# A change to a kernel

A Trainium2 kernel in raw Bass. Each change is traced through the code before it is run; then its result is given, and at the end why.

## The inputs

From the reference program:

~~~python
D_MODEL = 1024
BATCH = 1
SEQ = 128
DEPTH = 1
DEC_BATCH = 1
DEC_SEQ = 256
PAST_LEN = 128
GRID_W = 64
D_MIX = D_MODEL
D_RNN = D_MIX // 2
D_FOURIER = D_MIX - D_RNN
RNN_HEADS = 8
RNN_HEAD_DIM = D_RNN // RNN_HEADS
CONV_W = 4
CONV_LEFT = 2
RG_C = 8.0
FOURIER_GROUPS = 4
FOURIER_GROUP_DIM = D_FOURIER // FOURIER_GROUPS
D_IN = 2 * D_RNN + D_FOURIER
N_GROUPS = 4
EXPERTS_PER_GROUP = 4
N_EXPERTS = N_GROUPS * EXPERTS_PER_GROUP
TOP_K = 2
D_EXPERT = D_MODEL // 2
ALPHA = (2.0 * DEPTH) ** 0.25
BETA = (8.0 * DEPTH) ** -0.25
LN_EPS = 1e-5
N_MOD = 6
kernel_name = "hybrid_rglru_fnet_hmoe_flow_step"
~~~

The reference program's inputs, by name, type and shape:

~~~text
x_prompt: float32 [1, 128, 1024]
x_sample: float32 [1, 256, 1024]
state_rglru: float32 [1, 1, 2, 512]
c: float32 [1, 1024]
c_ctx: float32 [1024]
ln_in_g: float32 [1024]
ln_in_b: float32 [1024]
w_ada: float32 [1, 1024, 6144]
b_ada: float32 [1, 6144]
w_in: float32 [1, 1024, 1536]
conv_w: float32 [1, 4, 512]
conv_b: float32 [1, 512]
rg_wa: float32 [1, 2, 8, 64, 64]
rg_ba: float32 [1, 2, 512]
rg_wi: float32 [1, 2, 8, 64, 64]
rg_bi: float32 [1, 2, 512]
rg_lam: float32 [1, 2, 512]
fn_w: float32 [1, 4, 128, 128]
fn_b: float32 [1, 512]
w_out: float32 [1, 1024, 1024]
ln1_g: float32 [1, 1024]
ln1_b: float32 [1, 1024]
router_g_w: float32 [1, 1024, 4]
router_g_b: float32 [1, 4]
router_e_w: float32 [1, 1024, 16]
router_e_b: float32 [1, 16]
ex_w_gate: float32 [1, 16, 1024, 512]
ex_w_up: float32 [1, 16, 1024, 512]
ex_w_down: float32 [1, 16, 512, 1024]
ln2_g: float32 [1, 1024]
ln2_b: float32 [1, 1024]
~~~

## The kernel

This version passes the check below. Parts that the changes do not touch are left out, as marked.

~~~python
from contextlib import ExitStack
import numpy as np
import concourse.bass as bass
from concourse import mybir
F32 = mybir.dt.float32
F32R = mybir.dt.float32r
BF16 = mybir.dt.bfloat16
I32 = mybir.dt.int32
ALU = mybir.AluOpType
ACT = mybir.ActivationFunctionType
AX = mybir.AxisListType
P = 128
D = 1024
KD = D // P
# ... lines 15 to 17 left out
NT = TOK // P
# ... lines 19 to 21 left out
NE = 16
NG = 4
EPG = NE // NG
FE = D // 2
KF = FE // P
GRID_W = 64
ALPHA = 2.0 ** 0.25
LN_EPS = 1e-5
W = SEQ + 3 + LAT + 1
TC = [0, SEQ + 3, SEQ + 3 + P]
SEG = [(0, SEQ), (SEQ + 3, LAT)]
SEGC = [(0, SEQ), (SEQ, LAT)]
XW = W + 3
UNIT = 4096
RING = 6
SLOTS = 7
NP1 = 17
HALF = P // 2
CAP = P
PASSES = TOK // CAP
NSLOT = 2 * TOK
HS = NSLOT // 2
XCOL = NSLOT + CAP
# ... lines 45 to 51 stand in the diff
C_COD4 = C_COD16 + 16
C_SUM = C_COD4 + 4
C_ROW = C_SUM + NG + NE
C_SEG = C_ROW + 4
C_IOTA = C_SEG + 3 * NE
NCONST = C_IOTA + NSLOT
F_CH, F_CTX, F_LAT = 0, 256, 512
F_TRI = F_LAT + 2 * 512
NDFT = F_TRI + 2 * P
A_C, A_CTX, A_BADA, A_LNG, A_LNB, A_CW, A_CB, A_L1G, A_L1B, NA = 0, 8, 16, 64, 72, 80, 96, 100, 108, 116
B_BA, B_BI, B_LAM, B_ST, B_FB, NB = 0, 8, 16, 24, 32, 36
SH1, SC1, G1, SH2, SC2, G2 = range(6)
def constants():
    c = np.zeros((P, NCONST), np.float32)
    c[:, C_ID:C_ID + P] = np.eye(P)
    c[:, C_IOTA:C_IOTA + NSLOT] = np.arange(NSLOT)
    c[:, C_COD16:C_COD16 + NE] = NE - np.arange(NE)
    c[:, C_COD4:C_COD4 + NG] = NG - np.arange(NG)
    c[:, C_ROW] = np.arange(P) % HALF
    for pb in range(PASSES):
# ... lines 72 to 89 left out
    freqs = (1.0 / (10000.0 ** (np.arange(q, dtype=np.float32) / q))).astype(np.float32)
    k = np.arange(GRID_W, dtype=np.float32)[:, None] * freqs[None]
    pos = np.concatenate([np.sin(k), np.cos(k)], axis=-1).astype(np.float32)
    return c, f, pos
def build(nc, t):
    ctx = ExitStack()
    with ctx:
        def sem(name):
            return ctx.enter_context(nc.semaphore(name))
        def at(name, off, shape, dt=F32):
            return nc.alloc_sbuf_tensor_at(name, shape, dt, offset=off)
        base = (nc._sbuf_addr_for_side("left") + 31) // 32 * 32
        RB = UNIT * 4
        ring = [at(f"ring{s}", base + s * RB, [P, UNIT]) for s in range(RING)]
        o = base + RING * RB
        xn = at("xn", o, [P, NT, D])
        o += NT * D * 4
        place = [o]
        def keep(name, shape, dt=F32):
            n = int(np.prod(shape[1:])) * (2 if dt == BF16 else 4)
# ... lines 110 to 123 stand in the diff
        cmod = keep("cmod", [P, 2, KD, 2])
        bga = keep("bga", [P, 16])
        slotd = at("slotd", place[0], [P, 2, NT])
        ab = at("ab", place[0] + 32, [P, 2])
        spl = keep("spl", [P, 6, 8])
        stat = keep("stat", [P, NT, 16])
        selq = keep("selq", [P, 4], F32R)
        stin = keep("stin", [P, 16])
        small = keep("small", [P, 8])
        pw = keep("pw", [P, 2, NT])
        wk = keep("wk", [P, 2, NT])
        comb = keep("comb", [P, NT, NE])
        totoff = keep("totoff", [P, 2, NE])
        io = keep("io", [P, 1 + PASSES, NE])
        cnt = keep("cnt", [P, 1 + NE + PASSES * NE], I32)
        rowid = keep("rowid", [P, 2, NT], I32)
        wr = keep("wr", [P, KD, 32])
        rb = keep("rb", [P, NG + NE])
        lg = keep("lg", [P, NT, NG + NE])
        router0 = place[0]
        rt = keep("rt", [P, 8, NT, NE])
        oh5 = at("oh5", router0, [P, NT, NG + NE])
        mark5 = at("mark5", router0 + 256, [P, NT, NG + NE])
        top5 = at("top5", router0 + 512, [P, 2, NT, 5])
        stq = at("stq", place[0], [P, 24])
        rs = keep("rs", [P, 12, NT])
        seltmp = at("seltmp", router0, [P, TOK])
        A0 = place[0]
        bg1 = at("bg1", A0 + 10240, [P, D])
        g1p = at("g1p", A0 + 14336, [P, 2, 512], F32R)
        lgT = at("lgT", A0, [P, TOK])
        tmp2 = at("tmp2", A0 + 10240, [P, 2, D])
        h2T = at("h2T", A0 + 18432, [P, KD, TOK])
        h2H = at("h2H", A0 + 30720, [P, NT, D], F32R)
        h2L = at("h2L", A0 + 43008, [P, NT, D], F32R)
        B0 = A0 + 39296
        rows0 = A0 + 55680
        end = rows0 + 8 * D * 4
        assert end <= base + nc.sbuf_bytes_remaining
        sel = at("sel", A0, [P, NT, NSLOT], F32R)
        Prow = at("Prow", A0 + 9216, [P, 2, TOK])
# ... lines 165 to 170 stand in the diff
        hid = at("hid", A0 + 36864, [P, FE])
        hTs = at("hTs", A0 + 38912, [P, KF, CAP])
        selT = [at("selT0", A0 + 40960, [P, TOK], F32R), at("selT1", A0 + 70016, [P, TOK], F32R)]
        y12 = at("y12", A0 + 43008, [P, NT, D])
# ... lines 175 to 180 stand in the diff
        ring.append(at("ring6", rows0 + 4 * D * 4, [P, UNIT]))
        g2r = at("g2r", rows0 + 4 * D * 4, [P, 2, D])
        ln2 = at("ln2", rows0 + 6 * D * 4, [P, 2, D])
        hT = at("hT", B0, [P, KD, W])
        mixT = at("mixT", B0 + 6272, [P, CR, TOK])
        rtmp = at("rtmp", B0 + KD * W * 4, [P, 2, W])
        assert KD * W * 4 + 2 * W * 4 <= RB and 6272 + CR * TOK * 4 <= KD * W * 4 and B0 + RB == rows0
        o = B0 + RB
        gr = at("gr", o, [P, CR, W]); o += CR * W * 4
        xf = at("xf", o, [P, FG, W]); o += FG * W * 4
        Z = at("Z", o, [P, 2, NT, 2 * P]); o += 2 * NT * 2 * P * 4
        mixed = at("mixed", o, [P, FG, 2, P]); o += 2 * P * 4
        fnw = at("fnw", o, [P, FG, P]); o += FG * P * 4
        dft = at("dft", o, [P, NDFT]); o += NDFT * 4
        hfb = at("hfb", o, [P, 2, W]); o += 2 * W * 4
        assert o <= end
        rows = at("rows", rows0, [P, 4, D])
        o = A0
        gtmp = at("gtmp", o, [P, 3, 4, W])
        pos = at("pos", o, [P, NT, D // 2])
        o += max(3 * 4 * W * 4, 2 * D * 4)
        xc = at("xc", o, [P, CR, W]); o += CR * W * 4
        xpad = at("xpad", o, [P, CR, XW + 1]); o += CR * (XW + 1) * 4
        lnin = at("lnin", A0, [P, 2, D])
        yfs = at("yfs", o, [P, CR, TOK])
        wbd = at("wbd", o, [P, 16, P]); o += 16 * P * 4
        assert o <= B0, (o, B0)
        rowA = at("rowA", B0 + 2 * RB, [P, P])
        rowB = at("rowB", B0 + 2 * RB + P * 4, [P, P])
        PS = ctx.enter_context(nc.psum_tensor("PS", [P, 8, 512], F32))
        s = {n: sem(n) for n in (
            "const_in iota_in rowA_in rowB_in lnin_in wbd_in smallw_in ln1_in ln2_in rtr_in cols_ps "
            "cols_sb cond_done zeroed ln_xhat xT_ps xT_sb mrow_sb modT_ps mod_sb h_done win_ps win_sb "
            "conv_done gate_ps gate_act rec_v mult_done q_done ta_done sq_done scan_done gelu_t gelu_th "
            "gelu_done yr_done mixed_ps mixed_sb z_ps z_sb f_ps yf_sb g1p_done row_ps row_sb mix_ps x1n "
            "x1_done mod2_done xh_ps ev_act ev_dve h2b_ps x1T_sb x1b_ps h2hi h2lo h2T_sb bg1_in part_ps lgT_sb lg_ps assign_done gap_done rank_ps route_done "
            "pos_pool p1_used state_done st_ps st_row st_out tri_done dve_step act_step pool_step "
            "pw_done selA_done sel_done prow_ps prow_sb disp_ps disp_sb tail0 io_done comb_done "
            "unit_used xs_ready sg_done silu_done hid_done ht_ps hts_done yh_done yl_done selA2 selT_done "
# ... lines 220 to 226 stand in the diff
        ring_in = [sem(f"ring_in{k}") for k in range(SLOTS)]
        def unit3(buf, n=512):
            return buf[:, :].rearrange("p (k n) -> p k n", n=n)
        def need(eng, name, value):
            if isinstance(value, int) and value <= 0:
                return
            eng.wait_ge(s[name], value)
        def p1_loaded(eng, u):
# ... lines 235 to 241 stand in the diff
        wout = t["w_out"][0].rearrange("(k p) n -> p k n", p=P)
        p1_units = ([(ada, SH1 * D), (ada, SC1 * D), (win, 0), (ada, SH1 * D + 512), (ada, SC1 * D + 512)]
                    + [(win, 1024), (win, 512)]
                    + [(ada, G1 * D), (ada, G1 * D + 512), (ada, SH2 * D), (ada, SH2 * D + 512),
                       (wout, 0), (ada, G2 * D + 512), (ada, SC2 * D), (ada, SC2 * D + 512),
                       (wout, 512), (ada, G2 * D)])
        WIN_UNIT = [2, 5, 6]
        CONSUMED = [0, 1, 3, 4, 2, 7, 8, 5, 9, 10, 6, 13, 14, 11, 15, 16, 12]
        ISSUED = [0, 1, 2, 3, 4, 5, 6, 7, 9, 10, 8, 13, 14, 11, 15, 16, 12]
        WOUT_UNIT = [11, 15]
        PIECES = [[(0, 0, 512), (1, 512, 512)], [(2, 0, 512), (3, 512, 512)], [(4, 0, 512), (5, 512, 256), (1, 768, 256)]]
        def consumed(u):
            return CONSUMED.index(u) + 1
        GATE_WITHIN = {5: 1, 6: 3, 7: 4, 8: 6}
        GATE_AFTER = {4: 0, 5: 2, 7: 5, 8: 7}
        ADA = [(SH1, 0), (SC1, 0), (SH1, 1), (SC1, 1), (G1, 0), (G1, 1), (SH2, 0), (SH2, 1), (SC2, 0), (SC2, 1),
               (G2, 0), (G2, 1)]
        ADA_UNIT = [0, 1, 3, 4, 7, 8, 9, 10, 13, 14, 16, 12]
        GA, GB, GG1, GD, GE = range(5)
# ... lines 261 to 286 left out
        def used(eng, v):
            need(eng, "unit_used", v + 1)
        def tokens_of(eng, e):
            return eng.value_load(cnt[0:1, 1 + e:2 + e], min_val=0, max_val=TOK)
        def fork(eng, n, few, many):
            with eng.If(n > HALF):
# ... lines 293 to 297 left out
        def overflow(eng, most, body, before=None, after=None):
# ... lines 299 to 327 left out
        def _(sp):
            for i in range(NT):
                tokens = t["x_prompt"][0] if i == 0 else t["x_sample"][0, (i - 1) * P:i * P]
                sp.dma_start(xn[:, i, :], tokens).then_inc(x_in[i], 16)
                for h in range(2):
                    src = t["pos"][2 * (i - 1) + h].partition_broadcast(HALF) if i else t["pos"]
                    sp.dma_start(pos[HALF * h:HALF * (h + 1), i, :], src).then_inc(pos_in[i], 16)
            for u in ISSUED:
                src, c0 = p1_units[u]
                if u >= RING:
                    sp.wait_ge(s["p1_used"], consumed(u - RING))
                dst, k0 = unit3(ring[(u + 1) % RING]), 0
                if u in half_in:
                    k0 = KD // 2
                    sp.dma_start(dst[:, 0:k0, :], src[:, 0:k0, c0:c0 + 512]).then_inc(half_in[u], 16)
                sp.dma_start(dst[:, k0:, :], src[:, k0:, c0:c0 + 512]).then_inc(ring_in[(u + 1) % RING], 16)
                if u == 6:
                    sp.wait_ge(s["zeroed"], 1)
                    for gi, n in enumerate(("rg_wa", "rg_wi")):
# ... lines 347 to 351 left out
                if u == 8:
                    sp.dma_start(cst[:, C_IOTA:], t["const"][:, C_IOTA:]).then_inc(s["iota_in"], 16)
            for v, e, j in [order[v] for v in (2, 3, RING, 0, 4, 5, 1)] + order[SLOTS:]:
# ... lines 355 to 363 left out
                if v == 1:
                    sp.dma_start(slot_rows[:, :], t["empty"].partition_broadcast(EMPTY + 16)).then_inc(s["empty_in"], 16)
            sp.wait_ge(s["unit_used"], NU - SLOTS + 1)
            for r, n in enumerate(("ln2_g", "ln2_b")):
# ... lines 368 to 370 left out
            def again(k, pb, e):
                sp.wait_ge(s["ov_acc"], k * NT + 1)
                for j in range(3):
                    w = experts[j][:, bass.ds(e, 1)]
# ... lines 375 to 378 left out
            for i in range(NT):
                dst = t["y_prompt"][0] if i == 0 else t["y_sample"][0, (i - 1) * P:i * P]
                for n, (c0, w_) in enumerate(((0, D),) if i < NT - 1 else ((0, 512), (512, 512))):
                    sp.wait_ge(s["fin_done"], i + n + 1)
                    sp.dma_start(dst[:, c0:c0 + w_], y12[:, i, c0:c0 + w_]).then_inc(s["out_done"], 16)
            sp.wait_ge(s["out_done"], 16 * (NT + 1))
        @block.scalar
        def _(act):
            n_step = [0]
            def root(n):
                i = n % NT
                act.wait_ge(s["var_done"], n + 1)
                act.activation(stat[:, i, 13:14], stat[:, i, 13:14], ACT.Sqrt).then_inc(s["root_done"], 1)
# ... lines 392 to 396 left out
            act.dma_start(cst[:, 0:C_IOTA], t["const"][:, 0:C_IOTA]).then_inc(s["const_in"], 16)
            act.dma_start(rowB[0:NB, :], t["colsB"]).then_inc(s["rowB_in"], 16)
            def decay():
                act.wait_ge(s["cols_sb"], 1)
                for q, c0 in enumerate((A_CTX, A_C)):
# ... lines 402 to 406 left out
            def ada_rows(g):
# ... lines 408 to 412 left out
                act.copy(mrow[:, :], PS[:, SUM_BANK[g], :]).then_inc(s["mrow_sb"], 1)
            def x_cols(i):
                if i == 0:
                    act.wait_ge(s["zeroed"], 3)
                for hf in range(2):
                    act.wait_ge(s["xT_ps"], 2 * i + hf + 1)
                    act.copy(hT[:, 4 * hf:4 * hf + 4, TC[i]:TC[i] + P],
# ... lines 420 to 459 left out
            for w in range(12):
                if w == 10:
                    act.wait_ge(s["state_done"], 8)
                    for r, n in enumerate(("ln_in_g", "ln_in_b")):
# ... lines 464 to 467 left out
                if w == 4:
                    act.wait_ge(s["mixed_ps"], 1)
                    for h in range(2):
                        last = act.copy(mixed[:, :, h, :], PS[:, 6 + h, :].rearrange("p (g j) -> p g j", j=P))
# ... lines 472 to 481 left out
                src = PS[:, w % 4, 0:W]
                if w < 4:
                    act.copy(xpad[:, c, 2:2 + W], src).then_inc(s["win_sb"], 1)
                elif w < 8:
                    act.copy(xf[:, c, :], src).then_inc(s["win_sb"], 1)
                else:
                    act.copy(gr[:, c, :], src).then_inc(s["win_sb"], 1)
# ... lines 489 to 492 left out
                if w >= 8:
                    act.wait_ge(s["z_ps"], c + 1)
                    act.copy(Z[:, c % 2, 0:2, :], PS[:, 6, :].rearrange("p (i n) -> p i n", n=256))
                    act.copy(Z[:, c % 2, 2, :], PS[:, 7, 0:256]).then_inc(s["z_sb"], 1)
# ... lines 497 to 499 left out
            act.copy(tri_ones[:, :, :], dft[:, F_TRI:].rearrange("p (a n) -> p a n", n=P)).then_inc(s["tri_done"], 1)
            act.wait_ge(s["yr_done"], CR)
            for k, n in enumerate(("ln1_g", "ln1_b")):
# ... lines 503 to 515 left out
            def h2_high(i):
                act.wait_ge(s["h2b_ps"], i + 1)
                act.copy(by_chunk(h2H[:, i, :]), by_row(token_ps(i))).then_inc(s["h2hi"], 1)
# ... lines 519 to 534 left out
            act.copy(lgT[:, 0:2 * P], PS[:, 0, 0:2 * P]).then_inc(s["lgT_sb"], 1)
# ... lines 536 to 540 left out
            act.wait_ge(s["x1b_ps"], 1)
            act.copy(xn[:, NT - 1, :], PS[:, 4:6, :].rearrange("p a n -> p (a n)")).then_inc(s["x1_done"], 1)
            ada_rows(GE)
            def x_out(n):
                h, k = n // KD, n % KD
                act.wait_ge(s["disp_ps"], n + 1)
                dst = (xTa if k < KD // 2 else xTb)[:, k % (KD // 2), h * HS:(h + 1) * HS]
                act.copy(dst, PS[:, 4 + n % 4, 0:HS]).then_inc(s["disp_sb"], 1)
            act.wait_ge(s["x1n"], NT + 1)
            for n in range(2 * KD):
                if n == KD // 2:
                    act.wait_ge(s["prow_ps"], 1)
                    act.copy(Prow[:, :, :], PS[:, 0:2, 0:TOK]).then_inc(s["prow_sb"], 1)
                    act.wait_ge(s["x1_done"], NT)
                x_out(n)
                if n == KD + 1:
                    act.wait_ge(s["gap_done"], 1)
                    act.activation(mark5[:, :, 2 * NG:3 * NG], mark5[:, :, NG:2 * NG], ACT.Exp).then_inc(s["pos_pool"], 1)
                    act.activation(rs[:, 9, :], rs[:, 8, :], ACT.Exp).then_inc(s["pos_pool"], 1)
            act.wait_ge(s["route_done"], 1)
# ... lines 561 to 583 stand in the diff
                off = offs[e] = act.value_load(cnt[0:1, 1 + NE + e:2 + NE + e], min_val=0, max_val=NSLOT)
                dst = xs[e % 2]
                if e == 1:
                    act.wait_ge(s["disp_sb"], 2 * KD)
                    act.wait_ge(s["sel_done"], 2 * NT)
                    act.wait_ge(s["tail0"], 1)
                if e >= 3:
                    used(act, unit(e - 2, 1))
                def few():
                    act.copy(dst[:, 0:KD // 2, 0:HALF], xTa[:, :, bass.ds(off, HALF)])
                    act.copy(dst[:, KD // 2:, 0:HALF], xTb[:, :, bass.ds(off, HALF)]).then_inc(s["xs_ready"], 1)
                def many():
                    act.copy(dst[:, 0:KD // 2, :], xTa[:, :, bass.ds(off, CAP)])
                    act.copy(dst[:, KD // 2:, :], xTb[:, :, bass.ds(off, CAP)]).then_inc(s["xs_ready"], 1)
                fork(act, n, few, many)
            def gate_tanh(e):
                used(act, unit(e, 0))
                need(act, "hid_done", e)
                fork(act, counts[e],
                     lambda: act.activation(sg[:, 0:FE // 2], PS[:, gate_bank(e), 0:FE // 2], ACT.Tanh, scale=0.5)
                     .then_inc(s["sg_done"], 1),
                     lambda: act.activation(sg[:, :], PS[:, gate_bank(e), :], ACT.Tanh, scale=0.5).then_inc(s["sg_done"], 1))
            def hid_out(e):
                act.wait_ge(s["ht_ps"], e + 1)
                if e:
                    used(act, unit(e - 1, 2))
                fork(act, counts[e],
                     lambda: act.copy(hTs[:, 0:2, :], PS[:, turn_bank(e), 0:2 * P].rearrange("p (c n) -> p c n", n=P))
                     .then_inc(s["hts_done"], 1),
                     lambda: act.copy(hTs[:, :, :], PS[:, turn_bank(e), :].rearrange("p (c n) -> p c n", n=P))
                     .then_inc(s["hts_done"], 1))
# ... lines 615 to 621 stand in the diff
                fork(act, counts[e],
                     lambda: act.copy(dst[:, 0:512], PS[:, 3, :]).then_inc(s["yh_done"], 1),
                     lambda: act.copy(dst[:, :], PS[:, 3:5, :].rearrange("p a n -> p (a n)")).then_inc(s["yh_done"], 1))
            counts[0] = tokens_of(act, 0)
            offs[0] = act.value_load(cnt[0:1, 1 + NE:2 + NE], min_val=0, max_val=NSLOT)
            x_in(1)
            gate_tanh(0)
            def g2_copy(n):
                if n == 0:
                    used(act, unit(NE - 2, 0))
                act.wait_ge(s["g2_ps"], n + 1)
                act.copy(g2r[:, n // 2, (n % 2) * 512:(n % 2 + 1) * 512], PS[:, 7, :]).then_inc(s["g2_sb"], 1)
            most = most_of(act)
            for e in range(LAST - 1):
                gate_tanh(e + 1)
                if e == G2_AT:
                    g2_copy(0)
                hid_out(e)
                if e == G2_AT:
                    g2_copy(1)
# ... lines 642 to 644 left out
                (rows_out if e < BY_ROWS else y_out)(e)
# ... lines 646 to 651 left out
            def again(k, pb, e):
                off = act.value_load(cnt[0:1, bass.ds(pb * NE + e + 1 + NE, 1)], min_val=0, max_val=NSLOT)
                act.wait_ge(s["ov_acc"], k * NT + 1)
                act.copy(xs[0][:, 0:KD // 2, :], xTa[:, :, bass.ds(off, CAP)])
                act.copy(xs[0][:, KD // 2:, :], xTb[:, :, bass.ds(off, CAP)]).then_inc(s["ov_xs"], 1)
# ... lines 657 to 659 left out
                act.copy(hTs[:, :, :], PS[:, 2, :].rearrange("p (c n) -> p c n", n=P)).then_inc(s["ov_hts"], 1)
                act.wait_ge(s["ov_y"], k + 1)
                act.copy(yh[:, :], PS[:, 3:5, :].rearrange("p a n -> p (a n)")).then_inc(s["ov_yh"], 1)
# ... lines 663 to 666 left out
        def _(dve):
# ... lines 668 to 675 left out
            def norm_var(x, st):
# ... lines 677 to 679 left out
                dve.tensor_scalar(st[:, 13:14], st[:, 13:14], LN_EPS, None, ALU.add).then_inc(s["var_done"], 1)
            def norm_root(st):
                n_norm[0] += 1
                dve.wait_ge(s["root_done"], n_norm[0])
# ... lines 684 to 687 left out
            def silu_cond():
# ... lines 689 to 691 left out
                for q, c0 in enumerate((A_CTX, A_C)):
# ... lines 693 to 695 left out
                dve.tensor_copy(cond32[:, :, 6:8], cond[:, :, :]).then_inc(s["cond_done"], 1)
# ... lines 697 to 745 left out
            def modulate(hf):
# ... lines 747 to 757 left out
                for k in range(k0, k0 + 4):
                    for q, (c0, n) in enumerate(SEG):
# ... lines 760 to 779 left out
            for b in range(2):
# ... lines 781 to 790 left out
                for it in range(4 * b, 4 * b + 4):
                    c, d = it // 2, it % 2
                    for n, (c0, m) in enumerate(SEG):
# ... lines 794 to 812 left out
            link(dve.tensor_copy(g1p[:, 0, :], mrow[:, :]))
            dve.tensor_tensor(g1p[:, 1, :], mrow[:, :], g1p[:, 0, :].bitcast(F32), ALU.subtract).then_inc(s["g1p_done"], 1)
# ... lines 815 to 844 left out
            for i in range(NT):
                st, q = stat[:, i, :], (1 if i else 0)
                for n, (bank, c0, w_) in enumerate(PIECES[i]):
# ... lines 848 to 866 left out
                dve.tensor_scalar(st[:, 13:14], st[:, 13:14], LN_EPS, None, ALU.add).then_inc(s["var_done"], 1)
# ... lines 868 to 933 left out
            def pick(m):
                h, i = m // NT, m % NT
                need(dve, "sel_done", m - 1)
                dve.tensor_scalar(selA[:, m % 2, :], cst[:, C_IOTA + h * HS:C_IOTA + (h + 1) * HS], pw[:, 0, i:i + 1],
                                  None, ALU.is_equal).then_inc(s["selA_done"], 1)
            def pick2(m):
                h, i = m // NT, m % NT
                dve.wait_ge(s["selA_done"], m + 1)
                dve.scalar_tensor_tensor(out=sel[:, i, h * HS:(h + 1) * HS], in0=cst[:, C_IOTA + h * HS:C_IOTA + (h + 1) * HS],
# ... lines 943 to 967 left out
            for j, oh in enumerate((oh1, oh2)):
# ... lines 969 to 972 left out
            link(dve.tensor_scalar(inv, pw[:, :, :], totoff[:, 1, BY_ROWS:BY_ROWS + 1], None, ALU.is_ge))
# ... lines 974 to 976 left out
            dve.tensor_tensor(rowid[:, :, :], pw[:, :, :], inv, ALU.add).then_inc(s["rowid_done"], 1)
# ... lines 978 to 985 left out
            dve.tensor_copy(strow[0:8, :], PS[0:8, 1, 0:P]).then_inc(s["st_row"], 1)
# ... lines 987 to 991 left out
            link(dve.reciprocal(wk[:, 0, :], total))
            link(dve.tensor_tensor(wk[:, 1, :], wk[:, 0, :], ratio, ALU.mult))
            step(dve.tensor_tensor(rt[:, 6], oh1, wide(wk[:, 0, :], NE), ALU.mult))
            link(dve.tensor_tensor(rt[:, 7], oh2, wide(wk[:, 1, :], NE), ALU.mult))
            dve.tensor_tensor(comb[:, :, :], rt[:, 6], rt[:, 7], ALU.add).then_inc(s["comb_done"], 1)
# ... lines 997 to 1013 left out
            def hidden(e):
                used(dve, unit(e, 1))
                dve.wait_ge(s["silu_done"], e + 1)
                need(dve, "ht_ps", e)
                fork(dve, counts[e], lambda: hid_part(up_bank(e), 0).then_inc(s["hid_done"], 1),
                     lambda: (hid_part(up_bank(e), 0), hid_part(up_bank(e), 1).then_inc(s["hid_done"], 1)))
            def choose(e):
                if e == BY_ROWS:
                    dve.wait_ge(s["io_done"], 1 + PASSES)
                    dve.wait_ge(s["prow_sb"], 1)
                    dve.wait_ge(s["comb_done"], 1)
                    dve.wait_ge(s["disp_sb"], 2 * KD)
                n = e - BY_ROWS
                need(dve, "selT_done", n)
                need(dve, "c_ps", NT * (n - 1))
                def rows_of(q):
                    dve.tensor_scalar(seltmp[:, :], Prow[:, 0, :], io[:, q, e:e + 1], None, ALU.is_equal)\
                        .then_inc(s["selA2"], 1)
                    dve.wait_ge(s["selA2"], n + 1)
                    dve.scalar_tensor_tensor(out=selT[e % 2][:, :], in0=Prow[:, 1, :], scalar=io[:, q, e:e + 1],
                                             in1=seltmp[:, :], op0=ALU.is_equal, op1=ALU.add).then_inc(s["selT_done"], 1)
                fork(dve, counts[e], lambda: rows_of(0), lambda: rows_of(1))
            def y_low(e):
                dve.wait_ge(s["yh_done"], e - BY_ROWS + 1)
                high, low = y_parts(e)
                fork(dve, counts[e],
                     lambda: dve.tensor_tensor(low[:, 0:512], PS[:, 3, :], high[:, 0:512].bitcast(F32), ALU.subtract)
# ... lines 1041 to 1066 stand in the diff
            def slot_marks():
                dve.wait_ge(s["st_out"], 16)
                dve.wait_ge(s["modT_ps"], COL_COUNT[GE])
                link(dve.tensor_scalar(slotd[:, :, :], pw[:, :, :], totoff[:, 1, LAST:], None, ALU.subtract))
                number = cst[:, C_IOTA:C_IOTA + P]
                for i in range(NT):
                    link(dve.tensor_scalar(selt[:, i, :], number, slotd[:, 0, i:i + 1], None, ALU.is_equal))
                    dve.scalar_tensor_tensor(out=selt[:, i, :], in0=number, scalar=slotd[:, 1, i:i + 1], in1=selt[:, i, :],
                                             op0=ALU.is_equal, op1=ALU.add).then_inc(s["slot_done"], 1)
            def slot_copy():
                counts[LAST] = tokens_of(dve, LAST)
                dve.wait_ge(s["slot_ps"], 1)
                dve.tensor_copy(ab[:, :], PS[:, 7, 0:2]).then_inc(s["ab_sb"], 1)
            def slot_gates():
                dve.wait_ge(s["ab_sb"], 1)
                dve.wait_ge(s["g2_sb"], 4)
                used(dve, unit(LAST - 1, 1))
                def rows_of(n):
                    for h in range(2):
                        r = slice(n * h, n * (h + 1)) if n < P else slice(0, P)
# ... lines 1087 to 1090 left out
                        r = slice(n * h, n * (h + 1)) if n < P else slice(0, P)
                        out = g2x[r, 0:512] if n < P else g2x[:, 512 * h:512 * (h + 1)]
                        dve.wait_ge(s["g2x_part"], 2)
                        dve.scalar_tensor_tensor(out=out, in0=g2r[r, 0, 512 * h:512 * (h + 1)], scalar=ab[r, 1:2], in1=out,
                                                 op0=ALU.mult, op1=ALU.add).then_inc(s["g2x_done"], 1)
                fork(dve, counts[LAST], lambda: rows_of(HALF), lambda: rows_of(P))
            def scale_last():
                used(dve, unit(LAST, 2))
                dve.wait_ge(s["g2x_done"], 2)
                fork(dve, counts[LAST],
                     lambda: dve.tensor_tensor(gz[:, 0:512], PS[:, 3, :], g2x[:, 0:512], ALU.mult).then_inc(s["z_done"], 1),
                     lambda: dve.tensor_tensor(gz[:, :], PS[:, 3:5, :].rearrange("p a n -> p (a n)"), g2x[:, :], ALU.mult)
                     .then_inc(s["z_done"], 1))
            most = most_of(dve)
            silu(0)
            hidden(0)
            for e in range(LAST - 1):
                silu(e + 1)
                if e > BY_ROWS:
                    gather(e - 1, 0)
# ... lines 1111 to 1125 stand in the diff
            gather(LAST - 2, 0)
            slot_copy()
            gather(LAST - 2, 1)
            slot_gates()
            y_low(LAST - 1)
            gather(LAST - 2, 2)
            choose(LAST)
            silu(LAST)
            gather(LAST - 1, 0)
            gather(LAST - 1, 1)
            hidden(LAST)
            gather(LAST - 1, 2)
            dve.wait_ge(s["x1_done"], NT)
            settle(1)
            settle(2)
            scale_last()
            def from_ps():
                dve.wait_ge(s["c_ps"], NT * (NE - BY_ROWS))
                for i in range(NT):
                    dve.tensor_copy(halves(y12[:, i, :]), both(REST[i])).then_inc(s["ov_back"], 1)
                dve.wait_ge(s["ov_back"], NT)
                dve.nop().then_inc(s["ov_acc"], 1)
            def to_ps():
                for i in range(NT):
                    dve.tensor_copy(both(REST[i]), halves(y12[:, i, :])).then_inc(s["ov_back"], 1)
                dve.wait_ge(s["ov_back"], 2 * NT)
            def again(k, pb, e):
# ... lines 1153 to 1159 left out
                row = io[:, bass.ds(pb + 1, 1), bass.ds(e, 1)].rearrange("p a b -> p (a b)")
# ... lines 1161 to 1167 left out
                for i in range(NT):
                    dve.wait_ge(s["ov_c"], k * NT + i + 1)
                    dve.wait_ge(s["ov_acc"], k * NT + i + 1)
                    dve.scalar_tensor_tensor(out=gsum[:, :], in0=PS[:, 5:7, :].rearrange("p a n -> p (a n)"),
                                             scalar=comb[:, i, bass.ds(e, 1)], in1=g2r[:, 1 if i else 0, :],
                                             op0=ALU.mult, op1=ALU.mult).then_inc(s["ov_part"], 1)
                    dve.wait_ge(s["ov_part"], k * NT + i + 1)
                    dve.tensor_tensor(y12[:, i, :], y12[:, i, :], gsum[:, :], ALU.add).then_inc(s["ov_acc"], 1)
                dve.wait_ge(s["ov_acc"], k * NT + NT + 1)
            overflow(dve, most, again, from_ps, to_ps)
            def rest_var(i):
                st = stat[:, i, :]
                dve.wait_ge(s["c_ps"], NT * (LAST - BY_ROWS) + i + 1)
# ... lines 1181 to 1183 left out
                dve.tensor_scalar(st[:, 13:14], st[:, 13:14], LN_EPS, None, ALU.add).then_inc(s["var_done"], 1)
            def spread(i):
                st, m = stat[:, i, :], y12[:, i, :]
# ... lines 1187 to 1201 left out
        def _(pool):
# ... lines 1203 to 1208 left out
            pool.memset(cond32[:, :, :], 0.0).then_inc(s["zeroed"], 1)
# ... lines 1210 to 1228 left out
                pool.wait_ge(s["gelu_th"], c + 1)
                link(pool.tensor_scalar(tg, tg, 1.0, None, ALU.add))
                pool.tensor_tensor(g, g, tg, ALU.mult).then_inc(s["gelu_done"], 1)
            pool.dma_start(wr[:, :, 0:NG], t["router_g_w"][0].rearrange("(k p) n -> p k n", p=P)).then_inc(s["rtr_in"], 16)
            pool.dma_start(wr[:, :, NG:NG + NE], t["router_e_w"][0].rearrange("(k p) n -> p k n", p=P)).then_inc(s["rtr_in"], 16)
            pool.dma_start(rb[:, 0:NG], t["router_g_b"].partition_broadcast(P)).then_inc(s["rtr_in"], 16)
            pool.dma_start(rb[:, NG:], t["router_e_b"].partition_broadcast(P)).then_inc(s["rtr_in"], 16)
            pool.wait_ge(s["ln1_in"], 32)
            for i in range(NT - 1):
                pool.wait_ge(s["xh_ps"], 2 * i + 2)
                link(pool.tensor_tensor(xn[:, i, :], xn[:, i, :], rows[:, 2, :], ALU.mult))
                pool.tensor_tensor(xn[:, i, :], xn[:, i, :], rows[:, 3, :], ALU.add).then_inc(s["x1_done"], 1)
            pool.wait_ge(s["sel_done"], 2 * NT)
            pool.wait_ge(s["x1_done"], NT)
            pool.memset(xTa[:, :, NSLOT:], 0.0)
            pool.memset(xTb[:, :, NSLOT:], 0.0).then_inc(s["tail0"], 1)
            pool.wait_ge(s["st_row"], 1)
            pool.dma_start(t["new_state"], strow[0:2 * CR, :]).then_inc(s["st_out"], 16)
            pool.wait_ge(s["st_out"], 16)
# ... lines 1248 to 1259 stand in the diff
            pool.tensor_tensor(y12[:, 0, :], y12[:, 0, :], xn[:, 0, :], ALU.add).then_inc(s["pool_settled"], 1)
        @block.tensor
        def _(pe):
            ident = cst[:, C_ID:C_ID + P]
            pe.wait_ge(s["const_in"], 16)
            pe.wait_ge(s["rowA_in"], 16)
            pe.transpose(PS[:, 7, 0:NA], rowA[0:NA, :], cst[0:NA, C_ID:C_ID + NA])
            pe.wait_ge(s["rowB_in"], 16)
            pe.transpose(PS[:, 7, NA:NA + NB], rowB[0:NB, :], cst[0:NB, C_ID:C_ID + NB]).then_inc(s["cols_ps"], 1)
            def ada_sums(n, ks=range(KD)):
                g = next(i for i, m in enumerate(MEMBERS) if n in m)
                m = n - MEMBERS[g][0]
                last = n == MEMBERS[g][-1]
                u = ADA_UNIT[n]
                if u in half_in:
                    pe.wait_ge(half_in[u], 16)
                else:
                    p1_loaded(pe, u)
                w = unit3(ring[(ADA_UNIT[n] + 1) % RING])
# ... lines 1279 to 1287 left out
                for k in ks:
# ... lines 1289 to 1291 left out
                    mm = pe.matmul(PS[32 * j:32 * j + 32, SUM_BANK[g], :], cond32[:, k, 6 - 2 * m:38 - 2 * m], w[:, k, :],
# ... lines 1293 to 1295 left out
            def ada_cols(g):
# ... lines 1297 to 1299 left out
                for q in range(4):
                    mm = pe.matmul(PS[:, bank, p0 + 2 * n_m * q:p0 + 2 * n_m * (q + 1)], mrow[:, q * P:(q + 1) * P],
                                   cst[:, C_SUM:C_SUM + 2 * n_m], start=True, stop=True)
                mm.then_inc(s["modT_ps"], 1)
            def g1_row(q):
                pe.wait_ge(s["g1p_done"], 1)
                for h in range(2):
                    for part in range(2):
                        mm = pe.matmul(PS[:, 2 + 4 * q + h, :], selq[:, 2 * h + q:2 * h + q + 1].broadcast_to([P, P]),
                                       g1p[:, part, :], start=(part == 0), stop=(part == 1))
# ... lines 1310 to 1371 left out
            def pos_dft(g):
# ... lines 1373 to 1375 left out
                need(pe, "yf_sb", g)
# ... lines 1377 to 1429 left out
            for i in range(NT):
                for m, (bank, c0, nc_) in enumerate(PIECES[i]):
# ... lines 1432 to 1438 left out
                    for n, c in enumerate((4, 5, 6, 7, 0, 1, 2, 3)):
# ... lines 1440 to 1499 left out
            def dispatch(n, tiles=range(NT)):
# ... lines 1501 to 1503 left out
                for i in tiles:
# ... lines 1505 to 1507 left out
                    for part in (h2H, h2L):
                        mm = pe.matmul(PS[:, 4 + n % 4, 0:HS], part[:, i, k * P:(k + 1) * P],
                                       sel[:, i, h * HS:(h + 1) * HS], start=(i == 0 and part is h2H),
                                       stop=(i == NT - 1 and part is h2L))
# ... lines 1512 to 1536 left out
            def project_in(e, j, ks=range(KD)):
                v = unit(e, j)
                if j == 0:
                    need(pe, "silu_done", e)
# ... lines 1541 to 1548 left out
                else:
                    need(pe, "hid_done", e)
# ... lines 1551 to 1557 left out
                def few():
                    for k in ks:
                        for h in range(2):
                            mm = pe.matmul(PS[HALF * h:HALF * (h + 1), bank, 0:FE // 2], x(k, HALF),
# ... lines 1562 to 1570 left out
            def turn(e):
                pe.wait_ge(s["hid_done"], e + 1)
                need(pe, "hts_done", e)
# ... lines 1574 to 1580 left out
            def project_out(e):
                v = unit(e, 2)
                pe.wait_ge(s["hts_done"], e + 1)
                if e <= BY_ROWS:
                    need(pe, "row_sb2", e)
                else:
                    pe.wait_ge(s["yh_done"], e - BY_ROWS)
                    pe.wait_ge(s["yl_done"], e - BY_ROWS)
                loaded(pe, v)
                w = weights(v, D)
                def few():
                    for f in range(KF):
                        x = hTs[:, f % 2, HALF * (f // 2):HALF * (f // 2 + 1)]
                        for h in range(2):
                            mm = pe.matmul(PS[HALF * h:HALF * (h + 1), 3, :], x, w[:, f, h * 512:(h + 1) * 512],
# ... lines 1596 to 1604 left out
            def combine(e, i):
                n = e - BY_ROWS
# ... lines 1607 to 1610 left out
                if e < LAST - 2:
                    need(pe, "acc_done", NT * n + i)
                elif e < LAST and (e, i) != (LAST - 2, 0):
                    pe.wait_ge(s["acc_done"], NT * n + i - 1)
# ... lines 1615 to 1617 left out
                def few():
                    for q, part in enumerate(parts):
                        for h in range(2):
                            mm = pe.matmul(PS[:, banks[h], :], m[HALF * h:HALF * (h + 1), i * P:(i + 1) * P],
                                           part[HALF * h:HALF * (h + 1), 0:512], start=(q == 0), stop=(q == 1))
                    mm.then_inc(s["c_ps"], 1)
                def many():
                    for q, part in enumerate(parts):
                        for h in range(2):
                            mm = pe.matmul(PS[:, banks[h], :], m[:, i * P:(i + 1) * P], part[:, h * 512:(h + 1) * 512],
# ... lines 1628 to 1630 left out
            def combine_last(i):
                if i == 0:
                    pe.wait_ge(s["z_done"], 1)
                    pe.wait_ge(s["selT_done"], NE - BY_ROWS)
                m = selT[LAST % 2][:, i * P:(i + 1) * P].bitcast(F32)
                def few():
                    for h in range(2):
                        mm = pe.matmul(PS[:, REST[i][h], :], m[HALF * h:HALF * (h + 1), :], gz[HALF * h:HALF * (h + 1), 0:512],
# ... lines 1639 to 1645 left out
            def rest(i):
                if i == 0:
                    pe.wait_ge(s["pool_settled"], 1)
                    pe.wait_ge(s["acc_done"], NT * (LAST - 1 - BY_ROWS) + 2)
# ... lines 1650 to 1652 left out
                for h in range(2):
                    pe.matmul(PS[:, REST[i][h], :], ident, y12[:, i, 512 * h:512 * (h + 1)], start=True, stop=False)
            def slot_weights():
# ... lines 1656 to 1659 left out
                def tiles(n):
                    for h in range(P // n):
                        for q, of in enumerate(((1, 2), (0,))):
                            for i in of:
                                mm = pe.matmul(PS[n * h:n * (h + 1), 7, q:q + 1], selt[:, i, 0:n], comb[:, i, LAST:],
                                               start=(i == of[0]), stop=(i == of[-1]))
                    mm.then_inc(s["slot_ps"], 1)
                fork(pe, counts[LAST], lambda: tiles(HALF), lambda: tiles(P))
            def g2_row(n):
                need(pe, "g2_sb", n)
# ... lines 1670 to 1677 left out
            for e in range(LAST - 1):
                project_in(e + 1, 0)
                if e > BY_ROWS:
# ... lines 1681 to 1687 left out
                if e > BY_ROWS:
# ... lines 1689 to 1692 left out
                if e > BY_ROWS:
# ... lines 1694 to 1715 left out
            def again(k, pb, e):
# ... lines 1717 to 1736 left out
                for i in range(NT):
                    pe.wait_ge(s["ov_acc"], k * NT + i + 1)
                    for part in (yh, yl):
                        for h in range(2):
                            mm = pe.matmul(PS[:, 5 + h, :], selT[0][:, i * P:(i + 1) * P],
                                           part[:, h * 512:(h + 1) * 512], start=(part is yh), stop=(part is yl))
# ... lines 1743 to 1770 left out
~~~

## The check

Each version is built for the chip and then run in the instruction-level simulator with its race detector on. The run must end, and the outputs must be finite and agree with the reference within bounds. A version can fail by a data race, a semaphore race, a deadlock, NaN or inf, wrong values, a read of memory that it has not written, or a refusal by the build. The simulator fills memory that was never written with NaN and refuses most reads of bytes that still belong to an earlier tile.

## Change 1, to the kernel above

~~~diff
--- before.py
+++ after.py
@@ -45,7 +45,7 @@
 NU = 3 * NE
 LAST = NE - 1
 G2_AT = NE - 3
-BY_ROWS = 8
+BY_ROWS = 7
 EMPTY = NSLOT + CAP
 C_ID = 0
 C_COD16 = 128
@@ -110,14 +110,14 @@
             n = (n + 31) // 32 * 32
             place[0] += n
             return at(name, place[0] - n, shape, dt)
+        cst0 = place[0]
         cst = keep("cst", [P, NCONST])
         tri_ones = keep("tri_ones", [P, 2, P], BF16)
         marks16 = keep("marks16", [P, NT, NE], BF16)
         before16 = keep("before16", [P, NT, NE], BF16)
+        strow = at("strow", place[0], [P, P])
+        mrow = keep("mrow", [P, 512])
         modT = keep("modT", [P, 6 * KD, 2])
-        strow = at("strow", place[0], [P, P])
-        selt = at("selt", place[0], [P, NT, P])
-        mrow = keep("mrow", [P, 512])
         cols = keep("cols", [P, NA + NB])
         cond = keep("cond", [P, KD, 2])
         cond32 = keep("cond32", [P, KD, 38])
@@ -165,6 +165,7 @@
         selA = at("selA", A0 + 26624, [P, 2, HS])
         xTa = at("xTa", A0 + 12288, [P, KD // 2, XCOL])
         xTb = at("xTb", rows0, [P, KD // 2, XCOL])
+        selt = at("selt", rows0 + KD // 2 * XCOL * 4, [P, NT, P])
         assert 12288 + KD // 2 * XCOL * 4 <= 26624 and KD // 2 * XCOL * 4 <= 16384
         xs = [at("xs0", A0 + 26624, [P, KD, CAP]), at("xs1", A0 + 30720, [P, KD, CAP])]
         sg = at("sg", A0 + 34816, [P, FE])
@@ -175,6 +176,7 @@
         yh = at("yh", A0, [P, D], F32R)
         yl = at("yl", A0 + 4096, [P, D], F32R)
         part = [at("part0", A0, [P, D]), at("part1", A0 + 4096, [P, D])]
+        stage = at("stage", cst0 + (C_IOTA + P + 31) // 8 * 8 * 4, [P, D])
         gsum = at("gsum", A0 + 26624, [P, D])
         gz = at("gz", base, [P, D])
         g2x = at("g2x", base + D * 4, [P, D])
@@ -220,7 +222,7 @@
             "c_ps acc_done main_done ov_in ov_xs ov_g ov_u ov_sg ov_silu ov_hid ov_ht ov_hts ov_y ov_yh "
             "ov_yl ov_selA ov_sel ov_c ov_part ov_acc "
             "g2_ps g2_sb slot_done slot_ps ab_sb g2x_part g2x_done z_done pool_settled settle_done ov_back fin_done "
-            "out_done var_done root_done rowid_done empty_in row_sb2 row_out got_done sum_done").split()}
+            "out_done var_done root_done rowid_done empty_in row_sb2 row_out got_in sum_done").split()}
         pos_in = [sem(f"pos_in{i}") for i in range(NT)]
         half_in = {u: sem(f"half_in{u}") for u in (1, 2)}
         x_in = [sem(f"x_in{i}") for i in range(NT)]
@@ -235,7 +237,6 @@
             slot = (u + 1) % RING
             eng.wait_ge(ring_in[slot], 16 * ((u + 1) // RING + (slot > 0)))
         slot_rows = nc.dram_tensor("slot_rows", (EMPTY + 16, D), F32).ap()
-        got_in = [sem(f"got_in{i}") for i in range(NT)]
         block = ctx.enter_context(nc.Block())
         ada = t["w_ada"][0].rearrange("(k p) n -> p k n", p=P)
         win = t["w_in"][0].rearrange("(k p) n -> p k n", p=P)
@@ -561,23 +562,26 @@
             counts, offs = {}, {}
             def rows_out(e):
                 used(act, unit(e, 2))
-                need(act, "row_out", 32 * e)
+                need(act, "row_out", 32 * (e - 1))
+                dst = part[e % 2]
                 if e == 0:
                     act.wait_ge(s["disp_sb"], 2 * KD)
                     act.wait_ge(s["empty_in"], 16)
                 off = offs[e]
                 def few():
-                    act.copy(part[0][:, 0:512], PS[:, 3, :]).then_inc(s["row_sb2"], 1)
+                    act.copy(dst[:, 0:512], PS[:, 3, :]).then_inc(s["row_sb2"], 1)
                     act.wait_ge(s["row_sb2"], e + 1)
+                    need(act, "row_out", 32 * e)
                     for h in range(2):
                         act.dma_start(slot_rows[bass.ds(off, HALF), 512 * h:512 * (h + 1)],
-                                      part[0][HALF * h:HALF * (h + 1), 0:512]).then_inc(s["row_out"], 16)
+                                      dst[HALF * h:HALF * (h + 1), 0:512]).then_inc(s["row_out"], 16)
                 def many():
-                    act.copy(part[0][:, :], PS[:, 3:5, :].rearrange("p a n -> p (a n)")).then_inc(s["row_sb2"], 1)
+                    act.copy(dst[:, :], PS[:, 3:5, :].rearrange("p a n -> p (a n)")).then_inc(s["row_sb2"], 1)
                     act.wait_ge(s["row_sb2"], e + 1)
+                    need(act, "row_out", 32 * e)
                     for h in range(2):
                         act.dma_start(slot_rows[bass.ds(off, CAP), 512 * h:512 * (h + 1)],
-                                      part[0][:, 512 * h:512 * (h + 1)]).then_inc(s["row_out"], 16)
+                                      dst[:, 512 * h:512 * (h + 1)]).then_inc(s["row_out"], 16)
                 fork(act, counts[e], few, many)
             def x_in(e):
                 n = counts[e] = tokens_of(act, e)
@@ -615,7 +619,7 @@
             def y_out(e):
                 used(act, unit(e, 2))
                 if e == BY_ROWS:
-                    act.wait_ge(s["sum_done"], NT)
+                    act.wait_ge(s["row_out"], 32 * BY_ROWS)
                 need(act, "c_ps", NT * (e - BY_ROWS))
                 need(act, "yl_done", e - BY_ROWS)
                 dst = y_parts(e)[0]
@@ -1041,26 +1045,28 @@
                      .then_inc(s["yl_done"], 1),
                      lambda: dve.tensor_tensor(low[:, :], PS[:, 3:5, :].rearrange("p a n -> p (a n)"),
                                                high[:, :].bitcast(F32), ALU.subtract).then_inc(s["yl_done"], 1))
-            def row_sum(i):
-                dve.wait_ge(got_in[i], 32)
-                y = y12[:, i, :]
-                dve.tensor_scalar(y, y, wk[:, 0, i:i + 1], None, ALU.mult).then_inc(s["got_done"], 1)
-                dve.wait_ge(s["got_done"], i + 1)
-                dve.scalar_tensor_tensor(out=y, in0=part[i % 2][:, :], scalar=wk[:, 1, i:i + 1], in1=y,
+            def add_rows(e):
+                k = e - 1 - BY_ROWS
+                i, j = k // 2, k % 2
+                dve.wait_ge(s["got_in"], 16 * (k + 1))
+                dve.wait_ge(s["acc_done"], NT * k + i + 1)
+                dve.scalar_tensor_tensor(out=y12[:, i, :], in0=stage[:, :], scalar=wk[:, j, i:i + 1], in1=y12[:, i, :],
                                          op0=ALU.mult, op1=ALU.add).then_inc(s["sum_done"], 1)
             def gather(e, i):
                 n = e - BY_ROWS
                 dve.wait_ge(s["c_ps"], NT * n + i + 1)
                 src, y = both(c_banks(e, i)), halves(y12[:, i, :])
                 if n == 0:
-                    dve.wait_ge(s["sum_done"], i + 1)
+                    dve.tensor_scalar(y, src, comb[:, i, e:e + 1], None, ALU.mult).then_inc(s["acc_done"], 1)
                 else:
                     dve.wait_ge(s["acc_done"], NT * (n - 1) + i + 1)
-                dve.scalar_tensor_tensor(out=y, in0=src, scalar=comb[:, i, e:e + 1], in1=y,
-                                         op0=ALU.mult, op1=ALU.add).then_inc(s["acc_done"], 1)
+                    need(dve, "sum_done", min(n, 2 * NT))
+                    dve.scalar_tensor_tensor(out=y, in0=src, scalar=comb[:, i, e:e + 1], in1=y,
+                                             op0=ALU.mult, op1=ALU.add).then_inc(s["acc_done"], 1)
             def settle(i):
                 m = y12[:, i, :]
                 dve.wait_ge(s["acc_done"], NT * (LAST - 1 - BY_ROWS) + i + 1)
+                dve.wait_ge(s["sum_done"], 2 * NT)
                 link(dve.tensor_tensor(m, m, g2r[:, 1, :], ALU.mult))
                 dve.scalar_tensor_tensor(out=m, in0=xn[:, i, :], scalar=ALPHA, in1=m, op0=ALU.mult, op1=ALU.add)\
                     .then_inc(s["settle_done"], 1)
@@ -1111,15 +1117,13 @@
                 hidden(e + 1)
                 if e >= BY_ROWS:
                     choose(e)
-                if e == BY_ROWS:
-                    for i in range(NT):
-                        row_sum(i)
                 if e > BY_ROWS:
                     gather(e - 1, 1)
                 if e >= BY_ROWS:
                     y_low(e)
                 if e > BY_ROWS:
                     gather(e - 1, 2)
+                    add_rows(e)
                 if e == G2_AT - 2:
                     slot_marks()
             choose(LAST - 1)
@@ -1248,12 +1252,11 @@
             link(pool.tensor_scalar(xn[:, 0, :], xn[:, 0, :], ALPHA, None, ALU.mult))
             pool.wait_ge(s["rowid_done"], 1)
             pool.wait_ge(s["row_out"], 32 * BY_ROWS)
-            for i in range(NT):
-                for j, dst in enumerate((y12[:, i, :], part[i % 2][:, :])):
-                    if i == 2 and j == 1:
-                        pool.wait_ge(s["sum_done"], 1)
-                    pool.indirect_dma_start(dst, None, slot_rows, bass.IndirectOffsetOnAxis(ap=rowid[:, j, i:i + 1], axis=0))\
-                        .then_inc(got_in[i], 16)
+            for k in range(2 * NT):
+                need(pool, "sum_done", k)
+                pool.indirect_dma_start(stage[:, :], None, slot_rows,
+                                        bass.IndirectOffsetOnAxis(ap=rowid[:, k % 2, k // 2:k // 2 + 1], axis=0))\
+                    .then_inc(s["got_in"], 16)
             pool.wait_ge(s["g2_sb"], 4)
             pool.wait_ge(s["acc_done"], NT * (LAST - 1 - BY_ROWS) + 1)
             link(pool.tensor_tensor(y12[:, 0, :], y12[:, 0, :], g2r[:, 0, :], ALU.mult))
~~~

### Trace

1. Hunks in order.
 - BY_ROWS 8 → 7: experts 0–6 go through DRAM rows, 7–15 through `combine`/`gather`.
 - Keep area: `cst0` recorded. `strow` and `mrow` move ahead of `modT`, and `selt` leaves `mrow`'s bytes.
 - `selt` is now at rows0 + KD//2*XCOL*4.
 - `stage` [P, D] is added over part of `cst` and what follows it.
 - Semaphores: `got_done` and the per-tile `got_in` list go; a single `got_in` comes.
 - `rows_out`: alternates `part[e % 2]`; `row_out` waits become 32*(e-1) before the copy and 32*e before the DMA.
 - `y_out`: the first wait becomes `row_out` 32*BY_ROWS.
 - DVE: `row_sum` becomes `add_rows`; `gather` with n == 0 now writes `y12` fresh; `settle` also waits `sum_done` 6.
 - DVE loop: the `row_sum` calls are gone and `add_rows(e)` runs for e = 8..13.
 - Pool: six indirect DMAs into `stage`, each after `sum_done` k.

2. Numbers. NT = 3, TOK = 384, NSLOT = 768, XCOL = 896. C_SUM = 148, C_ROW = 168, C_SEG = 172, C_IOTA = 220, NCONST = 988. LAST = 15, G2_AT = 13.

3. Does `stage` cover anything still live? Its start is (220+128+31)//8*8*4 = 376*4 = 1504, its end 5600. `cst` is 3952 bytes padded to 3968, `tri_ones` runs to 4480, `marks16` to 4576, `before16` to 4672, and `strow`/`mrow` start at 4672, with `mrow` ending at 6720. So `stage` covers cst columns 376..987, the three bf16/rank tiles, `strow` and 928 bytes of `mrow`. `slot_marks` reads columns 220..347, below 376. `ident`, C_SUM and C_ROW lie lower still. The `strow` DMA is closed by `pool.wait_ge(s["st_out"], 16)` before the gathers. The upper iota is read by `pick`/`pick2` on DVE, ahead of `sel` and dispatch, and `row_out` 224 follows `disp_sb` 16. `mrow`'s last reader is `ada_cols(GE)` on PE; its place is left out, so the order against the first gather is not shown.

4. Rows on ACT. e = 0 and e = 1 wait for nothing that matters before the copy. e = 2 waits `row_out` 32 before reusing part0. Before its DMAs, expert e waits for 32*e, so at most two DMAs are open and the value 32*(e-1) can only mean that experts up to e-2 have landed. Expert 6 ends at 224 = 32*7, which is what both `y_out` and Pool await. The counts agree.

5. The sum chain. `add_rows(8)`: k = 0, i = 0, j = 0, waits `got_in` 16 and `acc_done` 1. Middle, e = 11: k = 3, i = 1, j = 1, waits `got_in` 64 and `acc_done` 11, which is gather(10,1). Last, e = 13: k = 5, i = 2, j = 1, waits 96 and `acc_done` 18. Pool issues DMA k only after `sum_done` k, so one DMA at a time feeds `got_in` and `stage` is not rewritten under a reader. `gather(8,·)` needs `sum_done` 1, incremented at the end of trip 8, before trip 9 calls it. `gather(13,·)` needs 6, given in trip 13. Pool's tile-0 settling waits `acc_done` 22 = gather(14,0), which itself needed `sum_done` 6. No cycle appears here.

6. `gather` with n == 0 writes `y12` from one PSUM input through `tensor_scalar`, so no unwritten bytes are read. `add_rows` has two SBUF inputs over all 128 partitions, both starting at partition 0; legal.

7. New place of `selt`. KD//2*XCOL*4 = 4*896*4 = 14336; size 3*128*4 = 1536, so rows0+14336..15872, below `ring6` at rows0+16384 and after `xTb`. What else sits there? `rows[:, 3, :]` (12288..16384) is dead once x1 is done. The next candidate is `selT = [..., at("selT1", A0 + 70016, [P, TOK], F32R)]`. rows0 = A0 + 55680, and 55680 + 14336 = 70016. `selT[1]` is 384*4 = 1536 bytes. `selt` and `selT[1]` are therefore exactly the same bytes.

8. Are their lifetimes disjoint? `selT[e % 2]` is index 1 for odd experts 7, 9, 11, 13, 15. `slot_marks()` runs when `e == G2_AT - 2`, i.e. e = 11. DVE trip 11: `choose(11)` writes selT[1]; gather(10,1); `y_low(11)`; gather(10,2); `add_rows(11)`; then `slot_marks` writes selt[:, 0..2, :], all of selT[1].

9. Has PE finished reading selT[1] for expert 11 by then? The reads are `combine(11, i)`, matmuls with `m[:, i*P:(i+1)*P]`, raising `c_ps` to 13, 14, 15. Before `slot_marks`, the highest `c_ps` DVE has waited for is NT*3+3 = 12, from gather(10,2). `gather(11,0)`, which waits 13, is in trip 12. `slot_marks` itself waits `st_out` 16, `modT_ps` COL_COUNT[GE], and its own links. None follows combine(11). `combine(11,0)` needs the low part from `y_low(11)`, so it cannot be assumed complete either; its printed condition is `acc_done` 12, given by gather(10,2), just before `add_rows(11)`.

10. Could unseen PE lines close it? A PE wait on `slot_done` ahead of combine(11) would only guarantee that the matrix is already overwritten with slot marks. The printed DVE code has no wait for `c_ps` 15 in or before `slot_marks`. So DVE writes and PE reads of the same SBUF bytes are unordered.

11. The other direction: `choose(13)` rewrites selT[1] in trip 13 after `selT_done` 6 and `c_ps` 15, neither of which names `slot_weights`, the PE reader of `selt`. That reader's call place is left out. It is a second possible conflict. The old `selt` lay over `mrow`, away from `selT1`, so the fault is new.

12. Weighing. The row, `stage` and counter changes hold on the printed lines, apart from the unseen `mrow` order. The overlay of `selt` on `selT1` fails on every input: `slot_marks` writes what combine(11) reads with nothing ordering them. Wrong values would follow too, but the race detector should report the unordered pair first. The forecast is a data race on selT1/selt in SBUF.

Verdict before the run: it fails with a data race (chance of passing: 4 in 100).

### Result

The version failed with a data race.

~~~text
RaceCondition: Single-core race (core 0)
WRITE(selt_104) without proper synchronization with prior op READ(selT1_111) which is PE instruction #1126, but this WRITE is only synchronized with PE instructions through #1107.
Prior Instruction I-5743 :  PE Matmult out=[dt.float32@PS_set+2560:[[4096, 128], [1, 512]]] in=[dt.float32r@yl_114_set:[[1024, 64], [1, 512]], dt.float32r@selT1_111_set:[[384, 64], [1, 128]]] start_tensor_calc=False stop_tensor_calc=True tile_size=(64, 128) tile_position=(0, 0) 
Current Instruction I-2953 : DVE TensorScalarPtr wait:S[dve_step]>=198 out=[dt.float32@selt_104_set:[[384, 128], [1, 128]]] in=[dt.float32@cst_56_set+220:[[988, 128], [1, 128]], dt.float32@slotd_68_set:[[6, 128], [1, 1]]] op0=AluOpType.is_equal reverse0=False op1=AluOpType.bypass reverse1=False apply_transpose=False is_tensor_scalar_addr=False is_scalar_tensor_tensor=False is_tensor_tensor_scan=False negate_second_output=False  update:S[dve_step]++1
~~~

## Trying a fix

Steps 7 to 10 found this: DVE's `selt_104` write (I-2953), covered only through PE #1107, meets PE #1126 (I-5743) reading `selT1_111`. Step 11's conflict ends likewise if `selt` moves onto bytes dead by `slot_marks`: `cond32` and `mrow`'s tail, behind its printed `modT_ps` wait.

~~~diff
--- before.py
+++ after.py
@@ -118,8 +118,9 @@
         strow = at("strow", place[0], [P, P])
         mrow = keep("mrow", [P, 512])
+        cond32 = keep("cond32", [P, KD, 38])
+        selt = at("selt", place[0] - NT * P * 4, [P, NT, P])
         modT = keep("modT", [P, 6 * KD, 2])
         cols = keep("cols", [P, NA + NB])
         cond = keep("cond", [P, KD, 2])
-        cond32 = keep("cond32", [P, KD, 38])
         cmod = keep("cmod", [P, 2, KD, 2])
         bga = keep("bga", [P, 16])
@@ -166,5 +167,4 @@
         xTa = at("xTa", A0 + 12288, [P, KD // 2, XCOL])
         xTb = at("xTb", rows0, [P, KD // 2, XCOL])
-        selt = at("selt", rows0 + KD // 2 * XCOL * 4, [P, NT, P])
         assert 12288 + KD // 2 * XCOL * 4 <= 26624 and KD // 2 * XCOL * 4 <= 16384
         xs = [at("xs0", A0 + 26624, [P, KD, CAP]), at("xs1", A0 + 30720, [P, KD, CAP])]
~~~

Measured from `cst0`, `mrow` ends at 6720 and the moved `cond32` at 7936, so `selt` takes 6400 to 7936. `stage` ends at 5600, `modT` starts at 7936, and the total is unchanged. The `modT_ps` wait should follow the last `cond32` and `mrow` reads, whose places are partly left out. A late unseen reader, or a fault after expert 11 that this race hid, remains the risk. A pass is likely. Chance of passing: 84 in 100.

The patched version passed the check.

The pass bears out the cause: by the printed offsets `selt` no longer shares bytes with `selT1`, and the reported pair is gone. The patched version was not run on a chip. The patch cures the fault and adds no wait; of the change, only the new place of `selt` is given up. That `cond32` and the tail of `mrow` are dead by `slot_marks` rests partly on left-out lines; the run reported no conflict there. The check reported no other fault.

## Why change 1 failed

The deciding rule comes from the message: an engine's write needs a synchronized path from another engine's earlier read of the same bytes. Before the change `selt` lay over `strow` and `mrow`, behind the waits of `slot_marks` for `st_out` and `modT_ps`, and shared nothing with `selT[1]`. A chip would be exposed too: the Trainium skill's architecture overview calls unsynced concurrent access to the same memory a real hazard.

The trace in hindsight. The forecast was right, by the right cause. Steps 7 to 9 decided it, and their numbers hold when recounted.

Step 1 is false for expert 15 (`LAST`) in "7–15 through `combine`/`gather`": that expert goes through `scale_last` and `combine_last`, and the last printed gather is `gather(LAST - 1, 2)`.

Step 4 is false in "e = 0 and e = 1 wait for nothing that matters before the copy": both wait for `used(act, unit(e, 2))`, and e = 0 also waits for `disp_sb` 16 and `empty_in` 16.

Step 12's "Wrong values would follow too" is unshown; the message lists the read as the prior instruction. Step 3 lists `tri_ones`, `marks16` and `before16` as covered but never closes their readers. Its `mrow` doubt rests on left-out lines, as does step 11's `slot_weights` doubt. The message settles neither. The patched version keeps `stage` over the same bytes and passed, so the check found no conflict there. In it `selt` and `selT1` no longer share bytes, so step 11's conflict is gone.

To carry over. When a scratch tile is moved to a hand-computed offset, add up its byte range and compare it with every other tile placed by `at(...)` or `keep(...)`, in bytes from a common base. For each overlap, find what orders the writes of each tile after the earlier reads and writes of the other at that trip, in both directions.
